# Two-layer trunk mixing SSD, gated MLP, convolution and LRU branches

A Trainium2 kernel in Tile, and a series of changes to it. Each change is traced through the code, then its result is given.

The kernel keeps activations feature-major, with 1024 prompt tokens and 8 sample tokens as NT = 1032 columns, and splits the float32 operands of its projections into a high and a low F32R part. `unit` loads one 128-column weight block with `load_w`, and `chunk` accumulates 24 matmuls into a PSUM bank of tag "mm" for each third of the columns before ScalarE or VectorE evacuates it. The even layer normalises and transposes the input into `hnh` and `hnl`, then runs the B, C, dt and x projections, a chunked SSD scan over eight blocks of 128 tokens, and a gated MLP; the odd layer adds convolution and LRU branches. Buffers come from tagged pools, those of `hp` with the slot counts in `NTAG`. The framework derives every semaphore from tile accesses, and a tile's slot is given on once all its accessors are done.

## The inputs

The reference program's inputs, by name, type and shape:

~~~text
x_prompt: float32 [1, 1024, 1024]
x_sample: float32 [8, 1, 1024]
state_ssm: float32 [1, 8, 16, 64, 128]
state_ssd_conv: float32 [1, 8, 3, 1536]
state_ccv: float32 [1, 8, 30, 1024]
state_lru_conv: float32 [1, 8, 3, 1024]
state_lru: float32 [1, 8, 1024]
norm_even: float32 [1, 1024]
w_in_even: float32 [1, 1024, 5648]
ssd_conv_w: float32 [1, 4, 1536]
ssd_conv_b: float32 [1, 1536]
ssd_dt_bias: float32 [1, 16]
ssd_a_log: float32 [1, 16]
ssd_d: float32 [1, 16]
ssd_norm: float32 [1, 1024]
gmlp_ln_g: float32 [1, 1024]
gmlp_ln_b: float32 [1, 1024]
gmlp_w_s: float32 [1, 8, 128, 128]
gmlp_b_s: float32 [1, 8, 128]
w_out_even: float32 [1, 2048, 1024]
norm_odd: float32 [1, 1024]
w_in_odd: float32 [1, 1024, 5120]
ccv_w: float32 [1, 31, 1024]
ccv_b: float32 [1, 1024]
ccv_ln_g: float32 [1, 1024]
ccv_ln_b: float32 [1, 1024]
lru_conv_w: float32 [1, 4, 1024]
lru_conv_b: float32 [1, 1024]
lru_wa: float32 [1, 16, 64, 64]
lru_ba: float32 [1, 1024]
lru_wx: float32 [1, 16, 64, 64]
lru_bx: float32 [1, 1024]
lru_lambda: float32 [1, 1024]
w_out_odd: float32 [1, 2048, 1024]
final_norm: float32 [1024]
~~~

## The kernel

This version passes the check below. Parts that the changes do not touch are left out, as marked.

~~~python
from contextlib import ExitStack
import concourse.bass as bass
import concourse.tile as tile
from concourse import mybir
from concourse._compat import with_exitstack
from concourse.masks import make_identity
F32 = mybir.dt.float32
F32R = mybir.dt.float32r
AF = mybir.ActivationFunctionType
OP = mybir.AluOpType
P = 128
L = 1024
NS = 8
NT = L + NS
CH = NT // 3
NB = 8
NC = 8
EPS = 1e-6
WPRI = 700
NTAG = {"xy": 8, "bc": 4, "S": 1, "xx": 2, "ce": 1, "cb": 2, "ld": 2, "ws": 2, "mt": 4}
RELU_ACT = 4
TPRI = 60
CPRI = 4000
LPRI = 200
PROW = {}
# ... lines 26 to 31 left out
PR_ALL = _r
PROW["bc_w"] = _r
PROW["bc_b"] = _r + 4
PR_BC = _r + 5
S_SSD, S_LRUC, S_LRU, S_BC = 0, 24, 48, 56
SR_ALL, SR_BC = 56, 80
@with_exitstack
def tile_trunk(ctx, tc, a, o):
    nc = tc.nc
    V, S, T, G, SY = nc.vector, nc.scalar, nc.tensor, nc.gpsimd, nc.sync
    cp = ctx.enter_context(tc.tile_pool(name="cp", bufs=1))
    wp = ctx.enter_context(tc.tile_pool(name="wp", bufs=2))
    hp = ctx.enter_context(tc.tile_pool(name="hp", bufs=1))
    sp = ctx.enter_context(tc.tile_pool(name="sp", bufs=2))
    pp = ctx.enter_context(tc.tile_pool(name="pp", bufs=1, space=bass.MemoryType.PSUM))
    dp = ctx.enter_context(tc.tile_pool(name="dp", bufs=1, space=bass.MemoryType.DRAM))
    def blk(tag, name, shape=None, dt=F32):
        return hp.tile(shape or [P, NT], dt, name=name, tag=tag, bufs=NTAG[tag])
    def bank(tag, name):
        return pp.tile([P, 512], F32, name=name, tag=tag, bufs=4 if tag == "mm" else 2)
    def dram(name, shape):
        return dp.tile(shape, F32, name=name, tag=name, bufs=1)
    def rowt(name):
        return sp.tile([38, P], F32, name=name, tag="rows", bufs=2)
    def rowb(src, off, n, parts=P):
        return bass.AP(tensor=src.tensor, offset=src.offset + off, ap=[[0, parts], [1, n]])
    def tok(c):
        return (P, c * P) if c < 8 else (NS, L)
    ident = cp.tile([P, P], F32, name="ident")
    make_identity(nc, ident)
    tri = cp.tile([P, P], F32, name="tri")
    one1 = cp.tile([P, 1], F32, name="one1")
    V.memset(one1, 1.0)
    ones = one1.to_broadcast([P, P])
    one1r = cp.tile([P, 1], F32R, name="one1r")
    V.tensor_copy(one1r, one1)
    onesr = one1r.to_broadcast([P, P])
    V.memset(tri, 1.0)
    G.affine_select(out=tri, in_=tri, pattern=[[1, P]], compare_op=OP.is_ge, fill=0.0, base=0, channel_multiplier=-1)
    epsc = cp.tile([P, 1], F32, name="epsc")
    V.memset(epsc, EPS)
    S.activation(sp.tile([P, 1], F32, name="pre", tag="xst"), epsc, AF.Sqrt)
    hnh = cp.tile([P, NB, NT], F32R, name="hnh")
    hnl = cp.tile([P, NB, NT], F32R, name="hnl")
    hn = [(hnh[:, k, :], hnl[:, k, :]) for k in range(NB)]
    def load_w(src, name, tags=None, pri=WPRI):
        with tc.high_priority(pri):
            raw = wp.tile([P, NB, P], F32, name="wr_" + name, tag="wr")
            SY.dma_start(raw, src.rearrange("(k p) c -> p k c", p=P))
            if tags is None:
                wh = wp.tile([P, NB, P], F32R, name="wh_" + name, tag="wh")
                wl = wp.tile([P, NB, P], F32R, name="wl_" + name, tag="wl")
            else:
                wh = blk(tags[0], "wh_" + name, [P, NB, P], F32R)
                wl = blk(tags[1], "wl_" + name, [P, NB, P], F32R)
            S.copy(wh, raw)
            V.tensor_sub(wl, raw, wh.bitcast(F32))
        return wh, wl
    def chunk(w, xs, c, name, evac, k0=0):
        wh, wl = w
        ps = bank("mm", f"mm_{name}_{c if isinstance(c, int) else c[0]}")
        cs = slice(c * CH, (c + 1) * CH) if isinstance(c, int) else slice(*c)
        out = ps[:, :cs.stop - cs.start]
        for i in range(NB):
            k = (i + k0) % NB
            xh, xl = xs[k]
            T.matmul(out, wh[:, k, :], xh[:, cs], start=i == 0, stop=False)
            T.matmul(out, wh[:, k, :], xl[:, cs], start=False, stop=False)
            T.matmul(out, wl[:, k, :], xh[:, cs], start=False, stop=i == NB - 1)
        evac(out, cs)
    def unit(src, xs, name, evac, k0=0):
        w = load_w(src, name)
        for c in range(3):
            chunk(w, xs, c, name, evac, k0)
    def split(src, h, l):
        S.copy(h, src)
        V.tensor_sub(l, src, h.bitcast(F32))
    def act_evac(dst, func, **kw):
        def f(ps, cs):
            S.activation(dst[:, cs], ps, func, **kw)
        return f
    def copy_evac(dst):
        def f(ps, cs):
            S.copy(dst[:, cs], ps)
        return f
    def windows(lo, width):
        out = []
        for w in range(0, width, P):
            m = min(P, width - w)
            out.append((lo + w + m - P, P - m, w))
        return out
    def rstd_bcast(R, s, n, lo, width, name):
        win = windows(lo, width)
        ps = bank("sA", "nst_" + name)
        for i, (w0, _, _) in enumerate(win):
            T.matmul(ps[:, i:i + 1], s[:, w0:w0 + P], one1, start=True, stop=True)
        st = sp.tile([P, 9], F32, name="st_" + name, tag="nst")[:, :len(win)]
        S.activation(st, ps[:, :len(win)], AF.Sqrt, bias=epsc, scale=1.0 / n)
        V.reciprocal(st, st)
        for q in range(0, len(win), 4):
            ps = bank("sA", f"nb_{name}{q}")
            end = 0
            for i in range(q, min(len(win), q + 4)):
                _, i0, w = win[i]
                end = w + P - i0
                T.matmul(ps[:, w - q * P:end - q * P], st[:, i:i + 1].to_broadcast([P, P]), ident[:, i0:], start=True, stop=True)
            S.copy(R[:, lo + q * P:lo + end], ps[:, :end - q * P])
        return R
    def ones_sum(src, width, name, tags):
        h, l = (blk(t, f"s{i}_" + name, [P, width], F32R) for i, t in zip("hl", tags))
        split(src, h, l)
        out = []
        for q in range(0, width, CH):
            ps = bank("sA", f"sum_{name}{q}")[:, :CH]
            T.matmul(ps, onesr, h[:, q:q + CH], start=True, stop=False)
            T.matmul(ps, onesr, l[:, q:q + CH], start=False, stop=True)
            out.append((slice(q, q + CH), ps))
        return out
    def rstd_wide(R, s, n, name, tags):
        for cs, ps in ones_sum(s, NT, name, tags):
            S.activation(R[:, cs], ps, AF.Sqrt, bias=epsc, scale=1.0 / n)
            V.reciprocal(R[:, cs], R[:, cs])
        return R
    x_p, x_s = a["x_prompt"][0], a["x_sample"].rearrange("b t d -> (b t) d")
    w_in_e, w_out_e = a["w_in_even"][0], a["w_out_even"][0]
    w_in_o, w_out_o = a["w_in_odd"][0], a["w_out_odd"][0]
    ZC, XC, DTC, UC, VC, GC = 0, 1024, 2560, 2576, 3600, 4624
    GAC, GBC, GCC, XDC, GDC = 0, 1024, 2048, 3072, 4096
    xts, ws = [], []
    for c in range(9):
        n = P if c < 8 else NS
        xt = blk("xy" if c < 8 else "ws", f"xt{c}", [P, L])
        SY.dma_start(xt[:n], x_p[c * P:(c + 1) * P] if c < 8 else x_s)
        xts.append(xt)
        if c == 0:
            gb = blk("ws", "gb", [P, L])
            SY.dma_start(gb, rowb(a["norm_even"], 0, L))
        if c in (2, 3):
            col = XC + 1024 + (c - 2) * 256
            ws.append(load_w(w_in_e[:, col:col + P], "BC"[c - 2] + "0", None, 0))
    rws = [blk("cb", "rw_B0"), blk("cb", "rw_C0")]
    def bc_chunk(c):
        for i in range(2):
            chunk(ws[i], hn, c, "BC"[i] + "0", copy_evac(rws[i]))
    def x_norm(c):
        n = P if c < 8 else NS
        xt = xts[c]
        xn = blk("mt", f"xn{c}", [P, L])
        st = sp.tile([P, 1], F32, name=f"xst{c}", tag="xst")
        S.activation(xn[:n], xt[:n], AF.Square, accum_out=st[:n])
        S.activation(st[:n], st[:n], AF.Sqrt, bias=epsc[:n], scale=1.0 / L)
        V.reciprocal(st[:n], st[:n])
        V.scalar_tensor_tensor(xn[:n], xt[:n], st[:n], gb[:n], op0=OP.mult, op1=OP.mult)
        for q in range(2):
            ps = bank(("sA", "sB")[q], f"xnT{c}{q}")
            for i in range(4):
                j = q * 4 + i
                T.transpose(ps[:, i * P:i * P + n], xn[:n, j * P:(j + 1) * P], ident[:n, :n])
            src = ps.rearrange("p (i t) -> p i t", i=4)[:, :, :n]
            dh = hnh[:, q * 4:q * 4 + 4, c * P:c * P + n]
            S.copy(dh, src)
            V.tensor_sub(hnl[:, q * 4:q * 4 + 4, c * P:c * P + n], src, dh.bitcast(F32))
    res0 = dram("res0", [NB, P, NT])
    def keep_x(cs):
        for c in cs:
            n = P if c < 8 else NS
            xo = blk("ld", f"xo{c}", [P, NB, P])
            for q in range(2):
                ps = bank("mm" if c == 0 else "sB", f"xT{c}{q}")
                for i in range(4):
                    j = q * 4 + i
                    T.transpose(ps[:, i * P:i * P + n], xts[c][:n, j * P:(j + 1) * P], ident[:n, :n])
                S.copy(xo[:, q * 4:q * 4 + 4, :n], ps.rearrange("p (i t) -> p i t", i=4)[:, :, :n])
            SY.dma_start(res0[:, :, c * P:c * P + n].rearrange("j p t -> p j t"), xo[:, :, :n])
    for c in range(9):
        x_norm(c)
        if c == 0:
            keep_x((0,))
    pc = cp.tile([P, NB, PR_BC], F32, name="pc")
    sc = cp.tile([P, NB, SR_BC], F32, name="sc")
    def pcol(name, j, k=0):
        return pc[:, j, PROW[name] + k:PROW[name] + k + 1]
    def load_params():
        pr = blk("bc", "pr", [P, L])
        hrow = sp.tile([2, 16], F32, name="hrow", bufs=1)
        SY.dma_start(hrow[0:1], a["ssd_d"])
        SY.dma_start(hrow[1:2], a["ssd_a_log"])
        for name, r in PROW.items():
            if name in ("bc_w", "bc_b", "ssd_d", "ssd_a_log"):
                continue
            src = a[name]
            if name == "ssd_conv_w":
                SY.dma_start(pr[r:r + 4], src[0, :, :L])
# ... lines 225 to 228 left out
            elif len(src.shape) == 3:
                SY.dma_start(pr[r:r + src.shape[1]], src[0])
            else:
                SY.dma_start(pr[r:r + 1], src)
        hexp = blk("bc", "hexp", [2, 16, 64])
        V.tensor_copy(hexp, hrow[:, :, None].to_broadcast([2, 16, 64]))
        SY.dma_start(pr[PROW["ssd_d"]:PROW["ssd_d"] + 2], hexp.rearrange("p h e -> p (h e)"))
        sr = blk("bc", "sr", [P, L])
# ... lines 237 to 241 left out
        for t, dst, rb, ra in ((pr, pc, PR_BC, PR_ALL), (sr, sc, SR_BC, SR_ALL)):
            for q in range(2):
                R = rb if q == 0 else ra
                ps = bank("sA", f"pct{rb}{q}")
                for i in range(4):
                    j = q * 4 + i
                    T.transpose(ps[:, i * P:i * P + R], t[:R, j * P:(j + 1) * P], ident[:R, :R])
                V.tensor_copy(dst[:, q * 4:q * 4 + 4, :R], ps.rearrange("p (i t) -> p i t", i=4)[:, :, :R])
    def tail_rows(t, lo, n, name, *outs):
        ps = bank("sA", "tl_" + name)
        T.transpose(ps[:n, :P], t[:, lo:lo + n], ident)
        rows = rowt("rows_" + name)
        S.copy(rows[:n], ps[:n, :P])
        i = 0
        for dst in outs:
            m = dst.shape[0]
            SY.dma_start(dst, rows[i:i + m])
            i += m
    def conv4(rw, dst, w, bcol, srow, j):
        pw, pb = PROW[w], PROW[bcol]
        col = lambda k: pc[:, j, pw + k:pw + k + 1]
        S.activation(dst, rw, AF.Identity, bias=pc[:, j, pb:pb + 1], scale=col(3))
        st = sc[:, j, srow:srow + 24].rearrange("p (b k) -> p k b", k=3)
        for k in range(3):
            V.scalar_tensor_tensor(dst[:, L:], st[:, k, :], col(k), dst[:, L:], op0=OP.mult, op1=OP.add)
        for k in range(3):
            d = 3 - k
            V.scalar_tensor_tensor(dst[:, d:L], rw[:, :L - d], col(k), dst[:, d:L], op0=OP.mult, op1=OP.add)
    def x_post(rw, col, j, bc, dst, name):
        conv4(rw, dst, "bc_w" if bc else "ssd_conv_w", "bc_b" if bc else "ssd_conv_b", S_BC if bc else S_SSD, j)
        S.activation(dst, dst, AF.Silu)
        tail_rows(rw, L - 3, 11, name, o["ssd_conv_prompt"][0, 0, :, col:col + P], o["ssd_conv_sample"][0, :, 2, col:col + P])
    def x_unit(col, j, bc, dst, name):
        rw = blk("mt", f"rw_{name}")
        unit(w_in_e[:, XC + col:XC + col + P], hn, name, copy_evac(rw))
        x_post(rw, col, j, bc, dst, name)
    Bm, Cm, xy = [None, None], [None, None], [None] * 8
    bcs = dram("bcs", [4, NS, P])
    def b_unit(g):
        Bm[g] = blk("bc", f"B{g}")
        x_unit(1024 + g * P, g, True, Bm[g], f"B{g}")
    def c_unit(g):
        Cm[g] = blk("bc", f"C{g}")
        x_unit(1280 + g * P, 2 + g, True, Cm[g], f"C{g}")
    def bc_rows(g):
        ps = bank("sA", f"bcs{g}")
        T.transpose(ps[:NS, :P], Bm[g][:, L:], ident)
        T.transpose(ps[:NS, P:2 * P], Cm[g][:, L:], ident)
        for i in range(2):
            t = rowt(f"bcr{g}{i}")
            S.copy(t[:NS], ps[:NS, i * P:(i + 1) * P])
            SY.dma_start(bcs[2 * g + i], t[:NS])
    def xj(j):
        xy[j] = blk("xy", f"x{j}")
        x_unit(j * P, j, False, xy[j], f"x{j}")
    load_params()
    Bm[0], Cm[0] = blk("bc", "B0"), blk("bc", "C0")
    for c in range(3):
        bc_chunk(c)
    x_post(rws[0], 1024, 0, True, Bm[0], "B0")
    x_post(rws[1], 1280, 2, True, Cm[0], "C0")
    dt = cp.tile([P, 144], F32, name="dt")
    dA = cp.tile([P, 128], F32, name="dA")
    csv = cp.tile([P, 128], F32, name="csv")
    dec = cp.tile([P, 128], F32, name="dec")
    dtot = cp.tile([P, 128], F32, name="dtot")
    sel = cp.tile([32, 16], F32, name="sel")
    dtb = cp.tile([P, 16], F32, name="dtb")
    ea = cp.tile([P, 16], F32, name="ea")
    csd = dram("csd", [8, 16, P])
    def softplus(dst, t, n, name):
        tm = blk("ld", "spt_" + name, [P, 4, n])
        e, s, s2, p = (tm[:, i, :] for i in range(4))
        V.scalar_tensor_tensor(e, t, -1.0, t, op0=OP.mult, op1=OP.max)
        S.activation(e, e, AF.Exp, scale=-1.0)
        V.tensor_scalar(s, e, 2.0, None, op0=OP.add)
        V.reciprocal(s, s)
        V.tensor_mul(s, s, e)
        V.tensor_mul(s2, s, s)
        V.tensor_scalar(p, s2, 1.0 / 15.0, None, op0=OP.mult)
        for q in (13.0, 11.0, 9.0, 7.0, 5.0, 3.0):
            V.scalar_tensor_tensor(p, p, 1.0 / q, s2, op0=OP.add, op1=OP.mult)
        V.scalar_tensor_tensor(p, p, 1.0, s, op0=OP.add, op1=OP.mult)
        V.tensor_scalar(e, t, 0.0, None, op0=OP.max)
        V.scalar_tensor_tensor(dst, p, 2.0, e, op0=OP.mult, op1=OP.add)
    def dt_unit():
        draw = blk("mt", "draw", [32, NT])
        with tc.high_priority(WPRI):
            raw = wp.tile([P, NB, 16], F32, name="wr_dt", tag="wr")
            SY.dma_start(raw, w_in_e[:, DTC:DTC + 16].rearrange("(k p) c -> p k c", p=P))
            whl = wp.tile([P, NB, 32], F32R, name="wh_dt", tag="wh")
            S.copy(whl[:, :, :16], raw)
            V.tensor_sub(whl[:, :, 16:], raw, whl[:, :, :16].bitcast(F32))
        for c in range(3):
            ps = bank("mm", f"mm_dt{c}")
            cs = slice(c * CH, (c + 1) * CH)
            for k, (xh, xl) in enumerate(hn):
                T.matmul(ps[:32, :CH], whl[:, k, :], xh[:, cs], start=k == 0, stop=False)
                T.matmul(ps[:16, :CH], whl[:, k, :16], xl[:, cs], start=False, stop=k == NB - 1)
            S.copy(draw[:, cs], ps[:32, :CH])
        V.tensor_add(sel, ident[:32, :16], ident[:32, 16:32])
        SY.dma_start(dtb, rowb(a["ssd_dt_bias"], 0, 16))
        ear = blk("mt", "ear", [P, 16])
        SY.dma_start(ear, rowb(a["ssd_a_log"], 0, 16))
        S.activation(ea, ear, AF.Exp)
        ps = bank("sA", "dtT")
        T.matmul(ps[:, 128:144], draw[:, :P], sel, start=True, stop=True)
        for c in range(9):
            n, lo = tok(c)
            T.matmul(ps[:n, c * 16:(c + 1) * 16], draw[:, lo:lo + n], sel, start=True, stop=True)
        dtr = blk("ld", "dtr", [P, 144])
        V.tensor_add(dtr.rearrange("p (c h) -> p c h", h=16), ps[:, :144].rearrange("p (c h) -> p c h", h=16),
                     dtb[:, None, :].to_broadcast([P, 9, 16]))
        softplus(dt, dtr, 144, "dt")
        V.scalar_tensor_tensor(dA.rearrange("p (c h) -> p c h", h=16), dt[:, :128].rearrange("p (c h) -> p c h", h=16),
                               -1.0, ea[:, None, :].to_broadcast([P, 8, 16]), op0=OP.mult, op1=OP.mult)
        ps = bank("sA", "cs")
        T.matmul(ps[:, :128], tri, dA, start=True, stop=True)
        T.matmul(ps[:, 128:256], ones, dA, start=True, stop=True)
        V.tensor_copy(csv, ps[:, :128])
        V.tensor_sub(dec, ps[:, 128:256], csv)
        S.activation(dec, dec, AF.Exp)
        S.activation(dtot, ps[:, 128:256], AF.Exp)
        csT = blk("ld", "csT", [16, 8, P])
        for q in range(2):
            ps = bank("sA", f"csT{q}")
            for i in range(4):
                c = q * 4 + i
                T.matmul(ps[:16, i * P:(i + 1) * P], dA[:, c * 16:(c + 1) * 16], tri, start=True, stop=True)
            S.copy(csT[:, q * 4:q * 4 + 4, :], ps[:16].rearrange("p (i t) -> p i t", i=4))
        SY.dma_start(csd.rearrange("c h l -> h c l"), csT)
    st2 = blk("S", "st2", [P, 2, 512])
    def ssd_group(g):
        h0 = g * 8
        st = st2[:, g, :]
        for c in range(NC):
            cs = slice(c * P, (c + 1) * P)
            tg = f"{g}_{c}"
            hs = c * 16 + h0
            cb_b = blk("cb", "csb" + tg, [P, 8, P])
            SY.dma_start(cb_b, rowb(csd, (c * 16 + h0) * P, 8 * P).rearrange("p (h l) -> p h l", h=8))
            px = bank("sB", "px" + tg)
            for i in range(4):
                T.transpose(px[:, i * P:(i + 1) * P], xy[g * 4 + i][:, cs], ident)
            x0 = sp.tile([P, 8, 64], F32, name="x0" + tg, tag="x0", bufs=1)
            V.tensor_mul(x0, px.rearrange("p (h e) -> p h e", h=8), dt[:, hs:hs + 8, None].to_broadcast([P, 8, 64]))
            x1 = blk("xx", "x1" + tg, [P, 2, 8, 64], F32R)
            pd = bank("sB", "pd" + tg)
            V.tensor_mul(pd.rearrange("p (h e) -> p h e", h=8), x0, dec[:, hs:hs + 8, None].to_broadcast([P, 8, 64]))
            xh, xl = (x1[:, i].rearrange("p h e -> p (h e)") for i in range(2))
            split(pd, xh, xl)
            pb = bank("sB", "pb" + tg)
            T.transpose(pb[:, :P], Bm[g][:, cs], ident)
            T.matmul(pb[:, P:2 * P], Bm[g][:, cs], Cm[g][:, cs], start=True, stop=True)
            bth, btl = (sp.tile([P, P], F32R, name=f"bt{i}" + tg, tag="bt" + i, bufs=1) for i in "hl")
            split(pb[:, :P], bth, btl)
            cbm = sp.tile([P, P], F32, name="cbm" + tg, tag="cbm", bufs=1)
            V.tensor_mul(cbm, pb[:, P:2 * P], tri)
            if c:
                ce = blk("ce", "ce" + tg, [P, 8, P])
                S.activation(ce, cb_b, AF.Exp)
                V.tensor_mul(ce, ce, Cm[g][:, None, cs].to_broadcast([P, 8, P]))
            for h in range(8):
                if h < RELU_ACT:
                    S.activation(cb_b[:, h, :], cb_b[:, h, :], AF.Relu, bias=csv[:, hs + h:hs + h + 1], scale=-1.0)
                else:
                    V.tensor_scalar(cb_b[:, h, :], cb_b[:, h, :], csv[:, hs + h:hs + h + 1], 0.0, op0=OP.subtract, op1=OP.min)
            if RELU_ACT:
                S.activation(cb_b[:, :RELU_ACT], cb_b[:, :RELU_ACT], AF.Exp, scale=-1.0)
            if RELU_ACT < 8:
                S.activation(cb_b[:, RELU_ACT:], cb_b[:, RELU_ACT:], AF.Exp)
            V.tensor_mul(cb_b, cb_b, cbm[:, None, :].to_broadcast([P, 8, P]))
            py = bank("sB", "py" + tg)
            for h in range(8):
                r0 = (h % 2) * 64
                dst = py[r0:r0 + 64, (h // 2) * P:(h // 2 + 1) * P]
                T.matmul(dst, x0[:, h, :], cb_b[:, h, :], start=True, stop=c == 0)
                if c:
                    T.matmul(dst, st[:, h * 64:(h + 1) * 64], ce[:, h, :], start=False, stop=True)
            for i in range(4):
                j = g * 4 + i
                V.scalar_tensor_tensor(xy[j][:, cs], xy[j][:, cs], pcol("ssd_d", j), py[:, i * P:(i + 1) * P],
                                       op0=OP.mult, op1=OP.add)
            pn = bank("sB", "pn" + tg)
            T.matmul(pn, bth, xh, start=True, stop=False)
            T.matmul(pn, bth, xl, start=False, stop=False)
            T.matmul(pn, btl, xh, start=False, stop=True)
            if c == 0:
                S.copy(st, pn)
            else:
                s3 = st.rearrange("p (h e) -> p h e", h=8)
                V.tensor_mul(s3, s3, dtot[:, hs:hs + 8, None].to_broadcast([P, 8, 64]))
                V.tensor_add(st, st, pn)
            yield
        pf = bank("sB", f"pf{g}")
        for i in range(4):
            T.transpose(pf[:, i * P:(i + 1) * P], st[:, i * P:(i + 1) * P], ident)
        so = blk("cb", f"so{g}", [P, 4, P])
        S.copy(so, pf.rearrange("p (i n) -> p i n", i=4))
        SY.dma_start(o["ssm_prompt"][0, 0, h0:h0 + 8].rearrange("(i h) p n -> (h p) i n", h=2), so)
    dtc = cp.tile([P, NB, NS], F32, name="dtc")
    dAc = cp.tile([P, NB, NS], F32, name="dAc")
    def sample_dt():
        ps = bank("sA", "dtc")
        dx = blk("ld", "dx", [NS, NS, 16])
        V.tensor_mul(dx, ident[:NS, :NS, None].to_broadcast([NS, NS, 16]), dt[:NS, None, 128:144].to_broadcast([NS, NS, 16]))
        T.matmul(ps[:, :P], ones[:NS], dx.rearrange("p b h -> p (b h)"), start=True, stop=True)
        bc = ps[:, :P].rearrange("p (b j e) -> p e j b", b=NS, e=2)
        for e in range(2):
            V.tensor_copy(dtc[e * 64:(e + 1) * 64], bc[e * 64:(e + 1) * 64, e])
        eac = sp.tile([P, NB], F32, name="eac", bufs=1)
        S.activation(eac, pc[:, :, PROW["ssd_a_log"]], AF.Exp)
        V.scalar_tensor_tensor(dAc, dtc, -1.0, eac[:, :, None].to_broadcast([P, NB, NS]), op0=OP.mult, op1=OP.mult)
        S.activation(dAc, dAc, AF.Exp)
    def ssd_sample(g):
# ... lines 457 to 460 left out
        for i in range(4):
# ... lines 462 to 464 left out
            xd = sp.tile([P, 2, NS], F32, name=f"xds{j}", tag="xds")
            V.tensor_mul(xd[:, 0], xy[j][:, L:], dtc[:, j, :])
            V.tensor_mul(h, h, dAc[:, j, :, None].to_broadcast([P, NS, P]))
            t = blk("ce", f"hb{j}", [P, NS, P])
            V.tensor_mul(t, bb, xd[:, 0, :, None].to_broadcast([P, NS, P]))
            V.tensor_add(h, h, t)
            SY.dma_start(o["ssm_sample"][0, :, 2 * j:2 * j + 2].rearrange("b h p n -> (h p) b n"), h)
# ... lines 472 to 476 left out
    vsd = dram("vsd", [NS, L])
    bst = blk("ws", "bst", [P, NB, NB, 6])
    mv = cp.tile([P, NB, 2], F32, name="mv")
    vsT = cp.tile([P, NB, NS], F32, name="vsT")
    def v_unit(j):
        t = blk("mt", f"vg{j}")
        unit(w_in_e[:, VC + j * P:VC + (j + 1) * P], hn, f"v{j}", copy_evac(t))
        S.activation(t, t, AF.Gelu_apprx_tanh)
        return lambda: v_post(j, t)
    def v_post(j, t):
        stg = blk("mt", f"vstg{j}", [P, NB, P])
        for q in range(2):
            ps = bank("sA", f"vT{j}{q}")
            for i in range(4):
                c = q * 4 + i
                T.transpose(ps[:, i * P:(i + 1) * P], t[:, c * P:(c + 1) * P], ident)
            S.copy(stg[:, q * 4:q * 4 + 4, :], ps.rearrange("p (i t) -> p i t", i=4))
        for c in range(8):
            V.bn_stats(bst[:, c, j, :], stg[:, c, :])
        SY.dma_start(vd[j], stg)
        ps = bank("sA", f"vTs{j}")
        T.transpose(ps[:NS, :P], t[:, L:], ident)
        r = rowt(f"vsr{j}")
        S.copy(r[:NS], ps[:NS, :P])
        SY.dma_start(vsd[:, j * P:(j + 1) * P], r[:NS])
    def v_norm():
# ... lines 503 to 505 left out
        V.reciprocal(mv[:, :, 1], mv[:, :, 1])
        vs = blk("mt", "vs", [NS, L])
        SY.dma_start(vs, vsd)
        b2 = sp.tile([NS, 2, 6], F32, name="vsb", bufs=1)
        for q in range(2):
            V.bn_stats(b2[:, q, :], vs[:, q * 512:(q + 1) * 512])
        m2 = sp.tile([NS, 2], F32, name="vsm", bufs=1)
# ... lines 513 to 515 left out
        V.tensor_scalar(vs, vs, m2[:, 0:1], m2[:, 1:2], op0=OP.subtract, op1=OP.mult)
        ps = bank("sA", "vsT")
        for j in range(8):
            T.transpose(ps[:, j * NS:(j + 1) * NS], vs[:, j * P:(j + 1) * P], ident[:NS, :NS])
        V.tensor_copy(vsT, ps[:, :64].rearrange("p (j b) -> p j b", j=NB))
        lgb = blk("mt", "lgb", [NS, L])
        SY.dma_start(lgb, rowb(a["gmlp_ln_g"], 0, L, NS))
        V.tensor_mul(vs, lgb, vs)
        lbb = blk("mt", "lbb", [NS, L])
        SY.dma_start(lbb, rowb(a["gmlp_ln_b"], 0, L, NS))
        V.tensor_add(vs, vs, lbb)
        SY.dma_start(o["gmlp_v_sample"].rearrange("a b t d -> (a b t) d"), vs)
    w00 = cp.tile([P, NB], F32, name="w00")
    gw = cp.tile([P, NB], F32, name="gw")
    mixw = {}
    def mix_weights():
        wsr = blk("ld", "wsr", [P, NB, P])
        SY.dma_start(wsr, a["gmlp_w_s"][0].rearrange("g t s -> t g s"))
        wsT = blk("ws", "wsT", [P, NB, P])
        for q in range(2):
            ps = bank("sA", f"wsT{q}")
            for i in range(4):
                T.transpose(ps[:, i * P:(i + 1) * P], wsr[:, q * 4 + i, :], ident)
            V.tensor_mul(wsT[:, q * 4:q * 4 + 4, :], ps.rearrange("p (i t) -> p i t", i=4),
                         tri[:, None, :].to_broadcast([P, 4, P]))
        bsb = blk("ld", "bsb", [P, NB, P])
        SY.dma_start(bsb, rowb(a["gmlp_b_s"], 0, L).rearrange("p (g t) -> p g t", g=NB))
        biasT = blk("ws", "biasT", [P, NB, P])
        for q in range(2):
            ps = bank("sA", f"rs{q}")
            T.matmul(ps, ones, wsT[:, q * 4:q * 4 + 4, :].rearrange("p g t -> p (g t)"), start=True, stop=True)
            for i in range(4):
                g = q * 4 + i
# ... lines 549 to 552 left out
        mixw["w"], mixw["b"] = wsT, biasT
    mbd = dram("mbd", [NB, P, NT])
    def u_unit(g):
        u = blk("mt", f"u{g}")
        unit(w_in_e[:, UC + g * P:UC + (g + 1) * P], hn, f"u{g}", copy_evac(u))
        S.activation(u, u, AF.Gelu_apprx_tanh)
        vl = blk("ld", f"vl{g}", [P, NB, P])
        SY.dma_start(vl, vd[g])
        for c in range(8):
            V.tensor_scalar(vl[:, c, :], vl[:, c, :], mv[:, c, 0:1], mv[:, c, 1:2], op0=OP.subtract, op1=OP.mult)
        return u, vl
    def g_unit(g, u, vl):
        wsT, biasT = mixw["w"], mixw["b"]
        s = blk("mt", f"sg{g}")
        unit(w_in_e[:, GC + g * P:GC + (g + 1) * P], hn, f"g{g}", act_evac(s, AF.Silu))
        V.tensor_mul(u, u, s)
        for q in range(2):
            ps = bank("sA", f"mx{g}{q}")
            for i in range(4):
                T.matmul(ps[:, i * P:(i + 1) * P], vl[:, q * 4 + i, :], wsT[:, g, :], start=True, stop=True)
            V.scalar_tensor_tensor(s[:, q * 512:(q + 1) * 512].rearrange("p (i t) -> p i t", i=4),
                                   ps.rearrange("p (i t) -> p i t", i=4), pcol("gmlp_ln_g", g),
                                   biasT[:, g:g + 1, :].to_broadcast([P, 4, P]), op0=OP.mult, op1=OP.add)
        V.scalar_tensor_tensor(s[:, L:], vsT[:, g, :], gw[:, g:g + 1], biasT[:, g, 0:1].to_broadcast([P, NS]),
                               op0=OP.mult, op1=OP.add)
# ... lines 578 to 584 left out
    def after(gens):
        while gens:
            try:
                next(gens[0])
                return
            except StopIteration:
                gens.pop(0)
    def run(seq, gens):
        post = None
        for f, *args in seq:
            nxt = f(*args)
            if post:
                post()
            post = nxt
            after(gens)
        if post:
            post()
# ... lines 602 to 621 left out
    def z_unit(j):
        t = blk("mt", f"sz{j}")
        unit(w_in_e[:, ZC + j * P:ZC + (j + 1) * P], hn, f"z{j}", act_evac(t, AF.Silu))
        V.tensor_mul(xy[j], xy[j], t)
        S.activation(t, xy[j], AF.Square)
        return t
    atags = (("bc", "xx"), ("bc", "xx"), ("bc", "ce"), ("bc", "ws"))
    dtags = (("mt", "xx"), ("mt", "xx"), ("mt", "ld"), ("mt", "ld"))
    def pair(tags, i, name):
        return blk(tags[i][0], "h_" + name, dt=F32R), blk(tags[i][1], "l_" + name, dt=F32R)
    def reload(src, dst, tag, name):
        t = blk(tag, name)
        SY.dma_start(t, src)
        split(t, *dst)
    def gated(j, R):
        V.scalar_tensor_tensor(xy[j], xy[j], pcol("ssd_norm", j), R, op0=OP.mult, op1=OP.mult)
    mb, ma = [None] * 8, [None] * 8
    for g in range(2):
# ... lines 640 to 649 left out
        if g == 0:
            R = rstd_wide(blk("mt", f"R{g}"), acc, 512, f"ga{g}", ("cb", "cb"))
# ... lines 652 to 657 left out
    def ob_full(j, t):
        SY.dma_start(res1[j], t)
        if j == 1:
            late["R"] = rstd_wide(blk("mt", "R1"), acc, 512, "ga1", ("mt", "mt"))
        elif 2 <= j < 6:
            i = j - 2
            gated(4 + i, late["R"])
            ma[4 + i] = hn[4 + i]
            split(xy[4 + i], *ma[4 + i])
    def out_pass(w, row0, mixes, res, name, dst, k0=0, extra=(), full=None, part=None, cuts=(0, 1, 2)):
        nb = NB - (len(extra) + 2 if extra else 0)
        def prep(j, tags=None, pri=WPRI):
            wt = load_w(w[row0:row0 + L, j * P:(j + 1) * P], f"{name}{j}", tags, pri)
            t = dst(j)
            SY.dma_start(t, res[j])
            def evac(ps, cs):
                V.tensor_add(t[:, cs], ps, t[:, cs])
            return wt, t, evac
# ... lines 676 to 686 left out
    def store_to(dst):
        return lambda j, t: SY.dma_start(dst[j], t)
# ... lines 689 to 694 left out
    def xdst(j):
        xT2[j] = blk("xy", f"x2_{j}")
        return xT2[j]
    def oa_full(j, t):
        SY.dma_start(res2[j], t)
        sq = blk("mt", f"sq{j}")
        S.activation(sq, t, AF.Square)
        if j == 0:
            nrm["acc"] = sq
        else:
            V.tensor_add(nrm["acc"], nrm["acc"], sq)
    a_cuts = ((0, 392), (392, 776), (776, NT))
    half = lambda i, n: slice(i % 2 * (NT // 2), i % 2 * (NT // 2) + n)
    def oa_part(c, ts):
# ... lines 709 to 722 left out
        R = nrm["R"]
# ... lines 724 to 732 left out
    cvec = cp.tile([P, NB, 2], F32, name="cvec")
    nl = sp.tile([P, NB], F32, name="nl", bufs=1)
    V.tensor_scalar(nl, pc[:, :, PROW["lru_lambda"]], -1.0, None, op0=OP.mult)
    spl = sp.tile([P, NB], F32, name="spl", bufs=1)
# ... lines 737 to 762 left out
        def ea_(ps, cs):
            V.tensor_mul(sb[:, cs], ps, sb[:, cs])
# ... lines 765 to 777 left out
    def conv31(j, gl):
# ... lines 779 to 789 left out
        rd = sp.tile([P, NS], F32, name=f"ccr{j}", tag="ccr")
# ... lines 791 to 804 left out
    def d_block(j):
        js = slice(j * P, (j + 1) * P)
        rw = blk("mt", f"rwd{j}")
        unit(w_in_o[:, XDC + j * P:XDC + (j + 1) * P], hn, f"xd{j}", copy_evac(rw))
        tail_rows(rw, L - 3, 11, f"lc{j}", o["lru_conv_prompt"][0, 0, :, js], o["lru_conv_sample"][0, :, 2, js])
        xc = blk("mt", f"xc{j}")
        conv4(rw, xc, "lru_conv_w", "lru_conv_b", S_LRUC, j)
        sgd = blk("ld", f"sgd{j}")
        unit(w_in_o[:, GDC + j * P:GDC + (j + 1) * P], hn, f"gd{j}", act_evac(sgd, AF.Silu))
        return lambda: d_post(j, js, rw, xc, sgd)
    def d_post(j, js, rw, xc, sgd):
        gi = blk("xx", f"gi{j}")
        gates(j, xc, rw, gi)
# ... lines 818 to 891 left out
    def x3dst(j):
        xT3[j] = blk("xy", f"x3_{j}")
        return xT3[j]
    fin = {}
    def final_half(c, q, early=False):
        n, lo = tok(c)
        if q == 0:
            fin[c] = (blk(("ce", "S", "ws")[c % 3], f"y{c}", [P, L]),
                      sp.tile([P, 3], F32, name=f"fst{c}", tag="fst", bufs=3), [])
# ... lines 901 to 929 left out
    def oc_part(c, ts):
        i = cuts.index(c)
        for t in toks[i]:
            if i < 2:
                final_half(t, 0)
            with tc.high_priority(TPRI if i == 2 else 0):
                final_half(t, 1)
            final_tok(t, 1 + (i == 2))
        if i == 1:
            for t in toks[2]:
                final_half(t, 0, True)
    out_pass(w_out_o, 0, mc, res3, "oc", x3dst, 4, (("bc", "bc"), ("bc", "bc")), lambda j, t: None, oc_part, cuts)
_INS = ['x_prompt', 'x_sample', 'state_ssm', 'state_ssd_conv', 'state_ccv', 'state_lru_conv', 'state_lru',
# ... lines 943 to 946 left out
_OUTS = [('y_prompt', (1, 1024, 1024)), ('y_sample', (8, 1, 1024)), ('ssm_prompt', (1, 1, 16, 64, 128)),
# ... lines 948 to 951 left out
def kernel(**inputs):
# ... lines 953 to 957 left out
    for name in _INS:
        v = np.ascontiguousarray(inputs[name])
        arrays[f"in_{name}_dram"] = v
        src = nc.dram_tensor(f"in_{name}_dram", v.shape, mybir.dt.from_np(v.dtype), kind="ExternalInput").ap()
        a[name] = src.rearrange("(o d) -> o d", o=1) if len(v.shape) == 1 else src
    for i, (name, shape) in enumerate(_OUTS):
        o[name] = nc.dram_tensor(f"out_{i}_dram", shape, F32, kind="ExternalOutput").ap()
# ... lines 965 to 969 left out
~~~

## The check

Each version is built for the chip and then run in the instruction-level simulator with its race detector on. The run must end, and the outputs must be finite and agree with the reference within bounds. A version can fail by a data race (a PSUM bank conflict among them), a semaphore race, a deadlock, NaN or inf, wrong values, a read of memory that it has not written, or a refusal by the build. The simulator fills memory that was never written with NaN and refuses most reads of bytes that still belong to an earlier tile. Tile gives a tile its slot at its first write; tiles of one tag take their slots in the order in which the code first writes them, while other ready work may be reordered; a deadlock over slots is found when the kernel is built.

## Change 1, to the kernel above

~~~diff
--- before.py
+++ after.py
@@ -141,11 +141,12 @@
         h, l = (blk(t, f"s{i}_" + name, [P, width], F32R) for i, t in zip("hl", tags))
         split(src, h, l)
         out = []
-        for q in range(0, width, CH):
-            ps = bank("sA", f"sum_{name}{q}")[:, :CH]
-            T.matmul(ps, onesr, h[:, q:q + CH], start=True, stop=False)
-            T.matmul(ps, onesr, l[:, q:q + CH], start=False, stop=True)
-            out.append((slice(q, q + CH), ps))
+        step = min(width, CH) if width % CH == 0 else width
+        for q in range(0, width, step):
+            ps = bank("sA", f"sum_{name}{q}")[:, :step]
+            T.matmul(ps, onesr, h[:, q:q + step], start=True, stop=False)
+            T.matmul(ps, onesr, l[:, q:q + step], start=False, stop=True)
+            out.append((slice(q, q + step), ps))
         return out
     def rstd_wide(R, s, n, name, tags):
         for cs, ps in ones_sum(s, NT, name, tags):
@@ -157,6 +158,12 @@
     w_in_o, w_out_o = a["w_in_odd"][0], a["w_out_odd"][0]
     ZC, XC, DTC, UC, VC, GC = 0, 1024, 2560, 2576, 3600, 4624
     GAC, GBC, GCC, XDC, GDC = 0, 1024, 2048, 3072, 4096
+    zero = blk("ce", "zero", [P, P])
+    V.memset(zero, 0.0)
+    def busy(n, name, lhs):
+        ps = bank("mm", "busy_" + name)
+        for _ in range(n):
+            T.matmul(ps[:, :P], lhs, zero, start=True, stop=True)
     xts, ws = [], []
     for c in range(9):
         n = P if c < 8 else NS
@@ -305,7 +312,6 @@
     csv = cp.tile([P, 128], F32, name="csv")
     dec = cp.tile([P, 128], F32, name="dec")
     dtot = cp.tile([P, 128], F32, name="dtot")
-    sel = cp.tile([32, 16], F32, name="sel")
     dtb = cp.tile([P, 16], F32, name="dtb")
     ea = cp.tile([P, 16], F32, name="ea")
     csd = dram("csd", [8, 16, P])
@@ -325,33 +331,30 @@
         V.tensor_scalar(e, t, 0.0, None, op0=OP.max)
         V.scalar_tensor_tensor(dst, p, 2.0, e, op0=OP.mult, op1=OP.add)
     def dt_unit():
-        draw = blk("mt", "draw", [32, NT])
         with tc.high_priority(WPRI):
             raw = wp.tile([P, NB, 16], F32, name="wr_dt", tag="wr")
             SY.dma_start(raw, w_in_e[:, DTC:DTC + 16].rearrange("(k p) c -> p k c", p=P))
             whl = wp.tile([P, NB, 32], F32R, name="wh_dt", tag="wh")
             S.copy(whl[:, :, :16], raw)
             V.tensor_sub(whl[:, :, 16:], raw, whl[:, :, :16].bitcast(F32))
-        for c in range(3):
-            ps = bank("mm", f"mm_dt{c}")
-            cs = slice(c * CH, (c + 1) * CH)
-            for k, (xh, xl) in enumerate(hn):
-                T.matmul(ps[:32, :CH], whl[:, k, :], xh[:, cs], start=k == 0, stop=False)
-                T.matmul(ps[:16, :CH], whl[:, k, :16], xl[:, cs], start=False, stop=k == NB - 1)
-            S.copy(draw[:, cs], ps[:32, :CH])
-        V.tensor_add(sel, ident[:32, :16], ident[:32, 16:32])
         SY.dma_start(dtb, rowb(a["ssd_dt_bias"], 0, 16))
         ear = blk("mt", "ear", [P, 16])
         SY.dma_start(ear, rowb(a["ssd_a_log"], 0, 16))
         S.activation(ea, ear, AF.Exp)
-        ps = bank("sA", "dtT")
-        T.matmul(ps[:, 128:144], draw[:, :P], sel, start=True, stop=True)
+        ps = bank("mm", "mm_dt")
         for c in range(9):
             n, lo = tok(c)
-            T.matmul(ps[:n, c * 16:(c + 1) * 16], draw[:, lo:lo + n], sel, start=True, stop=True)
+            o0 = c * 32
+            for k, (xh, xl) in enumerate(hn):
+                T.matmul(ps[:n, o0:o0 + 32], xh[:, lo:lo + n], whl[:, k, :], start=k == 0, stop=False)
+                T.matmul(ps[:n, o0:o0 + 16], xl[:, lo:lo + n], whl[:, k, :16], start=False, stop=k == NB - 1)
         dtr = blk("ld", "dtr", [P, 144])
-        V.tensor_add(dtr.rearrange("p (c h) -> p c h", h=16), ps[:, :144].rearrange("p (c h) -> p c h", h=16),
-                     dtb[:, None, :].to_broadcast([P, 9, 16]))
+        d3 = dtr.rearrange("p (c h) -> p c h", h=16)
+        p3 = ps[:, :288].rearrange("p (c h) -> p c h", h=32)
+        V.memset(dtr[:, 128:], 0.0)
+        for n, cs in ((P, slice(0, 8)), (NS, slice(8, 9))):
+            V.tensor_add(d3[:n, cs], p3[:n, cs, :16], dtb[:n, None, :].to_broadcast([n, cs.stop - cs.start, 16]))
+            V.tensor_add(d3[:n, cs], d3[:n, cs], p3[:n, cs, 16:])
         softplus(dt, dtr, 144, "dt")
         V.scalar_tensor_tensor(dA.rearrange("p (c h) -> p c h", h=16), dt[:, :128].rearrange("p (c h) -> p c h", h=16),
                                -1.0, ea[:, None, :].to_broadcast([P, 8, 16]), op0=OP.mult, op1=OP.mult)
~~~

The change makes dt_unit accumulate dt per token directly in the mm_dt bank, drops draw and sel, gives ones_sum a width-dependent step, and adds a zero tile with a busy helper. Two things are to be checked: whether every mm_dt element that the adds into dtr read has been written, and whether zero gives back the single "ce" slot before the first later tile of that tag needs it.

`T.matmul(ps[:n, o0:o0 + 32], ...)` gives group `c` columns 32c to 32c+31, so nine groups fill 288 of 512 columns. Groups 0 to 7 write 128 rows and group 8 writes `NS` = 8. Each group opens with `start=True` on its 32 columns. The Trainium skill, page "PSUM — Partial Sum Buffer", says such a start clears the bank's written bits in the quadrants it writes but keeps its data, and no later group addresses earlier columns. The adds read 128 rows of groups 0 to 7 and 8 rows of group 8, so every element read is written. `softplus` reads all 144 columns of `dtr`; the last 16 have `V.memset(dtr[:, 128:], 0.0)` under them on every row.

`zero` is the first tile of tag "ce", which has one slot. Its one executed access is `V.memset(zero, 0.0)`; the matmul naming it sits in `busy`, which the diff defines without a call. The release therefore waits only for that memset, which depends on nothing, and the next "ce" tile follows it. `rstd_wide` passes `NT` = 3 × 344, so `step` equals `CH`.

Verdict: it passes the check.

Result: the version passed the check.

## Change 2, to the kernel above

~~~diff
--- before.py
+++ after.py
@@ -305,7 +305,6 @@
     csv = cp.tile([P, 128], F32, name="csv")
     dec = cp.tile([P, 128], F32, name="dec")
     dtot = cp.tile([P, 128], F32, name="dtot")
-    sel = cp.tile([32, 16], F32, name="sel")
     dtb = cp.tile([P, 16], F32, name="dtb")
     ea = cp.tile([P, 16], F32, name="ea")
     csd = dram("csd", [8, 16, P])
@@ -325,33 +324,28 @@
         V.tensor_scalar(e, t, 0.0, None, op0=OP.max)
         V.scalar_tensor_tensor(dst, p, 2.0, e, op0=OP.mult, op1=OP.add)
     def dt_unit():
-        draw = blk("mt", "draw", [32, NT])
         with tc.high_priority(WPRI):
             raw = wp.tile([P, NB, 16], F32, name="wr_dt", tag="wr")
             SY.dma_start(raw, w_in_e[:, DTC:DTC + 16].rearrange("(k p) c -> p k c", p=P))
             whl = wp.tile([P, NB, 32], F32R, name="wh_dt", tag="wh")
             S.copy(whl[:, :, :16], raw)
             V.tensor_sub(whl[:, :, 16:], raw, whl[:, :, :16].bitcast(F32))
-        for c in range(3):
-            ps = bank("mm", f"mm_dt{c}")
-            cs = slice(c * CH, (c + 1) * CH)
-            for k, (xh, xl) in enumerate(hn):
-                T.matmul(ps[:32, :CH], whl[:, k, :], xh[:, cs], start=k == 0, stop=False)
-                T.matmul(ps[:16, :CH], whl[:, k, :16], xl[:, cs], start=False, stop=k == NB - 1)
-            S.copy(draw[:, cs], ps[:32, :CH])
-        V.tensor_add(sel, ident[:32, :16], ident[:32, 16:32])
         SY.dma_start(dtb, rowb(a["ssd_dt_bias"], 0, 16))
         ear = blk("mt", "ear", [P, 16])
         SY.dma_start(ear, rowb(a["ssd_a_log"], 0, 16))
         S.activation(ea, ear, AF.Exp)
-        ps = bank("sA", "dtT")
-        T.matmul(ps[:, 128:144], draw[:, :P], sel, start=True, stop=True)
-        for c in range(9):
+        ps = bank("mm", "mm_dt")
+        for c in (8, *range(8)):
             n, lo = tok(c)
-            T.matmul(ps[:n, c * 16:(c + 1) * 16], draw[:, lo:lo + n], sel, start=True, stop=True)
+            o0 = c * 32
+            for k, (xh, xl) in enumerate(hn):
+                T.matmul(ps[:n, o0:o0 + 32], xh[:, lo:lo + n], whl[:, k, :], start=k == 0, stop=False)
+                T.matmul(ps[:n, o0:o0 + 16], xl[:, lo:lo + n], whl[:, k, :16], start=False, stop=k == NB - 1)
         dtr = blk("ld", "dtr", [P, 144])
-        V.tensor_add(dtr.rearrange("p (c h) -> p c h", h=16), ps[:, :144].rearrange("p (c h) -> p c h", h=16),
-                     dtb[:, None, :].to_broadcast([P, 9, 16]))
+        d3 = dtr.rearrange("p (c h) -> p c h", h=16)
+        p3 = ps[:, :288].rearrange("p (c h) -> p c h", h=32)
+        V.tensor_add(d3, p3[:, :, :16], dtb[:, None, :].to_broadcast([P, 9, 16]))
+        V.tensor_add(d3, d3, p3[:, :, 16:])
         softplus(dt, dtr, 144, "dt")
         V.scalar_tensor_tensor(dA.rearrange("p (c h) -> p c h", h=16), dt[:, :128].rearrange("p (c h) -> p c h", h=16),
                                -1.0, ea[:, None, :].to_broadcast([P, 8, 16]), op0=OP.mult, op1=OP.mult)
~~~

The change removes draw and sel, and makes dt_unit accumulate all nine token groups in the mm_dt bank, the sample group first, with two full-height adds into dtr. Two things are to be checked: whether all 128 partitions of the mm_dt columns read through p3 have been written, and whether each group's start=True leaves the finished sums of the other groups in the bank intact.

`for c in (8, *range(8)):` runs the sample group first, and `tok(8)` returns `NS` = 8 rows. Its 16 matmuls write rows 0 to 7 of columns 256 to 287. Groups 0 to 7 write 128 rows, but only columns 0 to 255. `V.tensor_add(d3, p3[:, :, :16], ...)` then reads 128 rows of all nine groups, including rows 8 to 127 of columns 256 to 271, which no matmul into `mm_dt` wrote.

Tag "mm" has 4 slots. `keep_x((0,))` takes two banks and the three `bc_chunk` calls take six, each of those six written over 128 rows and 344 columns. `mm_dt` comes after these eight, so its bank is a reused one, and those rows still belong to an earlier tile. The simulator refuses the read. On a chip the stale rows would do no harm to `sample_dt`, which takes `dt[:NS, None, 128:144]`.

At the second place, group 0's `start=True` clears written bits and leaves data. No later matmul addresses columns 256 to 287, so the finished sums stay intact. The first add is where the version stops.

Verdict: it reads memory that it has not written, or goes out of bounds.

Result: the version read memory that it had not written, or went out of bounds.

~~~text
RuntimeError: Attempt to read data for psum tensor mm_dt_589 (id: 33) accessed memory that's potentially conflicting with
  - mm_B0_1_429 (line 51, id: 27)
~~~

## Change 3, on top of change 1

~~~diff
--- before.py
+++ after.py
@@ -141,12 +141,11 @@
         h, l = (blk(t, f"s{i}_" + name, [P, width], F32R) for i, t in zip("hl", tags))
         split(src, h, l)
         out = []
-        step = min(width, CH) if width % CH == 0 else width
-        for q in range(0, width, step):
-            ps = bank("sA", f"sum_{name}{q}")[:, :step]
-            T.matmul(ps, onesr, h[:, q:q + step], start=True, stop=False)
-            T.matmul(ps, onesr, l[:, q:q + step], start=False, stop=True)
-            out.append((slice(q, q + step), ps))
+        for q in range(0, width, CH):
+            ps = bank("sA", f"sum_{name}{q}")[:, :CH]
+            T.matmul(ps, onesr, h[:, q:q + CH], start=True, stop=False)
+            T.matmul(ps, onesr, l[:, q:q + CH], start=False, stop=True)
+            out.append((slice(q, q + CH), ps))
         return out
     def rstd_wide(R, s, n, name, tags):
         for cs, ps in ones_sum(s, NT, name, tags):
@@ -158,12 +157,6 @@
     w_in_o, w_out_o = a["w_in_odd"][0], a["w_out_odd"][0]
     ZC, XC, DTC, UC, VC, GC = 0, 1024, 2560, 2576, 3600, 4624
     GAC, GBC, GCC, XDC, GDC = 0, 1024, 2048, 3072, 4096
-    zero = blk("ce", "zero", [P, P])
-    V.memset(zero, 0.0)
-    def busy(n, name, lhs):
-        ps = bank("mm", "busy_" + name)
-        for _ in range(n):
-            T.matmul(ps[:, :P], lhs, zero, start=True, stop=True)
     xts, ws = [], []
     for c in range(9):
         n = P if c < 8 else NS
@@ -173,13 +166,26 @@
         if c == 0:
             gb = blk("ws", "gb", [P, L])
             SY.dma_start(gb, rowb(a["norm_even"], 0, L))
-        if c in (2, 3):
-            col = XC + 1024 + (c - 2) * 256
-            ws.append(load_w(w_in_e[:, col:col + P], "BC"[c - 2] + "0", None, 0))
+        if c in (1, 2):
+            col = XC + 1024 + (c - 1) * 256
+            ws.append(load_w(w_in_e[:, col:col + P], "BC"[c - 1] + "0", None, 0))
     rws = [blk("cb", "rw_B0"), blk("cb", "rw_C0")]
+    x_cuts = ((0, 256), (256, 512), (512, 768), (768, NT))
+    def bc_first():
+        n = x_cuts[0][1]
+        ps = [bank("mm", f"mm_{x}0_first")[:, :n] for x in "BC"]
+        for (wh, _), out in zip(ws, ps):
+            for k in range(NB):
+                T.matmul(out, wh[:, k, :], hnh[:, k, :n], start=k == 0, stop=False)
+        for (wh, wl), out, rw in zip(ws, ps, rws):
+            for k in range(NB):
+                T.matmul(out, wl[:, k, :], hnh[:, k, :n], start=False, stop=False)
+            for k in range(NB):
+                T.matmul(out, wh[:, k, :], hnl[:, k, :n], start=False, stop=k == NB - 1)
+            S.copy(rw[:, :n], out)
     def bc_chunk(c):
         for i in range(2):
-            chunk(ws[i], hn, c, "BC"[i] + "0", copy_evac(rws[i]))
+            chunk(ws[i], hn, x_cuts[c], "BC"[i] + "0", copy_evac(rws[i]))
     def x_norm(c):
         n = P if c < 8 else NS
         xt = xts[c]
@@ -198,6 +204,7 @@
             dh = hnh[:, q * 4:q * 4 + 4, c * P:c * P + n]
             S.copy(dh, src)
             V.tensor_sub(hnl[:, q * 4:q * 4 + 4, c * P:c * P + n], src, dh.bitcast(F32))
+        return xn
     res0 = dram("res0", [NB, P, NT])
     def keep_x(cs):
         for c in cs:
~~~

The change restores the fixed ones_sum step, removes zero and busy, loads the B0 and C0 weights earlier, adds bc_first, switches bc_chunk to x_cuts, and returns xn from x_norm. Two things are to be checked: whether the calls made write rws over all NT columns before x_post reads them, and whether the earlier load_w calls obtain their wr and wh slots without a cycle of waits.

`bc_chunk(c)` now passes `x_cuts[c]`, and `chunk` turns that pair into `slice(*c)`. `x_cuts` has four entries, (0, 256), (256, 512), (512, 768) and (768, NT). The loop that calls it stands outside the diff and still reads `for c in range(3):`, so `copy_evac` writes columns 0 to 767 of each tile in `rws`. `bc_first` is defined without a call, and its own range is columns 0 to 255 only.

The next statement is `x_post(rws[0], 1024, 0, True, Bm[0], "B0")`. It enters `conv4`, whose first instruction, `S.activation(dst, rw, AF.Identity, ...)`, reads all 1032 columns of `rw`. Columns 768 to 1031, 264 per partition, have no writer. They include all eight sample tokens, so a chip would compute with whatever the slot held.

At the second place, `wr`, `wh` and `wl` have two slots each in `wp`, and the two early `load_w` calls make the first two tiles of each tag. Each gets a free slot and waits for no release, so no cycle forms there.

Verdict: it reads memory that it has not written, or goes out of bounds.

Result: the version read memory that it had not written, or went out of bounds.

~~~text
RuntimeError: Attempt to read data for sbuf tensor rw_B0_122 (id: 30) accessed memory that's partially uninitialized
~~~

## Change 4, to the kernel above

~~~diff
--- before.py
+++ after.py
@@ -344,14 +344,20 @@
         ear = blk("mt", "ear", [P, 16])
         SY.dma_start(ear, rowb(a["ssd_a_log"], 0, 16))
         S.activation(ea, ear, AF.Exp)
-        ps = bank("sA", "dtT")
-        T.matmul(ps[:, 128:144], draw[:, :P], sel, start=True, stop=True)
+        ps = bank("mm", "mm_dt")
         for c in range(9):
             n, lo = tok(c)
-            T.matmul(ps[:n, c * 16:(c + 1) * 16], draw[:, lo:lo + n], sel, start=True, stop=True)
+            o0 = c * 32
+            for k, (xh, xl) in enumerate(hn):
+                T.matmul(ps[:n, o0:o0 + 32], xh[:, lo:lo + n], whl[:, k, :], start=k == 0, stop=False)
+                T.matmul(ps[:n, o0:o0 + 16], xl[:, lo:lo + n], whl[:, k, :16], start=False, stop=k == NB - 1)
         dtr = blk("ld", "dtr", [P, 144])
-        V.tensor_add(dtr.rearrange("p (c h) -> p c h", h=16), ps[:, :144].rearrange("p (c h) -> p c h", h=16),
-                     dtb[:, None, :].to_broadcast([P, 9, 16]))
+        d3 = dtr.rearrange("p (c h) -> p c h", h=16)
+        p3 = ps[:, :288].rearrange("p (c h) -> p c h", h=32)
+        V.memset(dtr[:, 128:], 0.0)
+        for n, cs in ((P, slice(0, 8)), (NS, slice(8, 9))):
+            V.tensor_add(d3[:n, cs], p3[:n, cs, :16], dtb[:n, None, :].to_broadcast([n, cs.stop - cs.start, 16]))
+            V.tensor_add(d3[:n, cs], d3[:n, cs], p3[:n, cs, 16:])
         softplus(dt, dtr, 144, "dt")
         V.scalar_tensor_tensor(dA.rearrange("p (c h) -> p c h", h=16), dt[:, :128].rearrange("p (c h) -> p c h", h=16),
                                -1.0, ea[:, None, :].to_broadcast([P, 8, 16]), op0=OP.mult, op1=OP.mult)
~~~

The change replaces the sel matmuls over draw with per-token accumulation into the mm_dt bank, and adds its two halves into dtr after a memset, while draw and sel are still computed. Two things are to be checked: whether the row limits on the adds keep every read of mm_dt within written elements, and whether the nine accumulation groups sharing that bank keep their sums apart.

`p3` views 288 columns of `mm_dt` as nine groups of 32. In groups 0 to 7, `tok` gives 128 rows; in group 8 it gives `NS` = 8. The loop `for n, cs in ((P, slice(0, 8)), (NS, slice(8, 9))):` bounds both adds by the same counts, so rows 8 to 127 of columns 256 to 287 are never read. `softplus` takes `dtr` whole, and the rows of its last 16 columns that the adds miss hold zeros from `V.memset(dtr[:, 128:], 0.0)`.

Each group issues 16 matmuls. The one at `k == 0` with `start=True` covers all 32 columns; the other 15 add to columns whose bits it set. The Trainium skill, page "PSUM — Partial Sum Buffer", states that a start clears bits over the bank and not data. The framework gives two TensorE instructions in one bank of a tile queue order, so a group ends before the next begins, and none returns to earlier columns, so nine sums stand side by side.

`draw` still receives three copies and then has no reader in `dt_unit`, so those copies are its last accesses and its "mt" slot is released after them. `whl` stays held until the last `mm_dt` matmul.

Verdict: it passes the check.

Result: the version passed the check.

## Change 5, on top of change 4

~~~diff
--- before.py
+++ after.py
@@ -305,7 +305,6 @@
     csv = cp.tile([P, 128], F32, name="csv")
     dec = cp.tile([P, 128], F32, name="dec")
     dtot = cp.tile([P, 128], F32, name="dtot")
-    sel = cp.tile([32, 16], F32, name="sel")
     dtb = cp.tile([P, 16], F32, name="dtb")
     ea = cp.tile([P, 16], F32, name="ea")
     csd = dram("csd", [8, 16, P])
@@ -325,27 +324,18 @@
         V.tensor_scalar(e, t, 0.0, None, op0=OP.max)
         V.scalar_tensor_tensor(dst, p, 2.0, e, op0=OP.mult, op1=OP.add)
     def dt_unit():
-        draw = blk("mt", "draw", [32, NT])
         with tc.high_priority(WPRI):
             raw = wp.tile([P, NB, 16], F32, name="wr_dt", tag="wr")
             SY.dma_start(raw, w_in_e[:, DTC:DTC + 16].rearrange("(k p) c -> p k c", p=P))
             whl = wp.tile([P, NB, 32], F32R, name="wh_dt", tag="wh")
             S.copy(whl[:, :, :16], raw)
             V.tensor_sub(whl[:, :, 16:], raw, whl[:, :, :16].bitcast(F32))
-        for c in range(3):
-            ps = bank("mm", f"mm_dt{c}")
-            cs = slice(c * CH, (c + 1) * CH)
-            for k, (xh, xl) in enumerate(hn):
-                T.matmul(ps[:32, :CH], whl[:, k, :], xh[:, cs], start=k == 0, stop=False)
-                T.matmul(ps[:16, :CH], whl[:, k, :16], xl[:, cs], start=False, stop=k == NB - 1)
-            S.copy(draw[:, cs], ps[:32, :CH])
-        V.tensor_add(sel, ident[:32, :16], ident[:32, 16:32])
         SY.dma_start(dtb, rowb(a["ssd_dt_bias"], 0, 16))
         ear = blk("mt", "ear", [P, 16])
         SY.dma_start(ear, rowb(a["ssd_a_log"], 0, 16))
         S.activation(ea, ear, AF.Exp)
         ps = bank("mm", "mm_dt")
-        for c in range(9):
+        for c in (8, *range(8)):
             n, lo = tok(c)
             o0 = c * 32
             for k, (xh, xl) in enumerate(hn):
~~~

The change deletes draw, sel and the matmuls that filled draw, and runs the mm_dt token groups with the sample group first. Two things are to be checked: whether the sums of the sample group in mm_dt survive the start=True matmuls of the eight groups that follow, and whether nothing that remains reads draw or sel or depends on their slots.

Group 8 now writes first: 16 matmuls into rows 0 to 7 of columns 256 to 287. Group 0 follows with `start=True` on 128 rows, which clears the written bits of the whole bank in all four quadrants, group 8's included, and leaves the data. The Trainium skill, page "TensorE: Matmul & The Clock Gate", says matmuls start and complete in program order, and the framework gives two TensorE instructions in one bank of a tile queue order, so group 8 has already added its last product. Groups 0 to 7 address columns 0 to 255 only, so no `start=False` matmul meets the cleared bits at 256 to 287. The adds then read 8 rows there and 128 rows elsewhere, all written.

`draw` is a local of `dt_unit`. In the version it starts from, the `mm_dt` matmuls already read `xh`, `xl` and `whl`, all still written here, and `dtr` is built from `p3` and `dtb`. `sel` had its own slot in `cp`, and its write `V.tensor_add(sel, ...)` goes with it. Dropping `draw` leaves one tile fewer ahead of `ear` in the four "mt" slots, and three banks fewer ahead of `mm_dt`. Neither adds a wait.

Verdict: it passes the check.

Result: the version passed the check.
